# A change to a kernel

A Trainium2 kernel in Tile. Each change is traced through the code before it is run; then its result is given, and at the end why.

## The inputs

From the reference program:

~~~python
D_MODEL = 1024
BATCH = 1
SEQ = 256
DEPTH = 4
CTX_LEN = 256
GRID_W = 64
CHUNK = 64
EPS = 1e-6
N_MOD = 6
GDN_HEADS = 4
GDN_DK = 128
GDN_DV = 128
GDN_W = GDN_HEADS * GDN_DV
CONV_K = 3
RWKV_HEADS = 8
RWKV_N = 64
RWKV_W = RWKV_HEADS * RWKV_N
DECAY_LORA = 64
ICL_LORA = 64
GATE_LORA = 128
RWKV_GN_EPS = 64e-5
MLSTM_HEADS = 4
MLSTM_DQK = 64
MLSTM_DV = 128
MLSTM_QK_W = MLSTM_HEADS * MLSTM_DQK
MLSTM_V_W = MLSTM_HEADS * MLSTM_DV
N_BRANCH = 3
BRANCH_W = 512
GDN_COLS = 4 * GDN_W + 4 * GDN_HEADS
RWKV_COLS = 3 * RWKV_W + 2 * DECAY_LORA + 2 * ICL_LORA + GATE_LORA
MLSTM_COLS = 2 * MLSTM_QK_W + 2 * MLSTM_V_W + 4 * MLSTM_HEADS
GATE_COLS = N_BRANCH * D_MODEL
IN_COLS = GDN_COLS + RWKV_COLS + MLSTM_COLS + GATE_COLS
N_EXPERTS = 16
CAP_FACTOR = 2
MOE_D_FF = 512
kernel_name = "hybrid_gdn_rwkv7_mlstm_ec_moe_dit"
~~~

The reference program's inputs, by name, type and shape:

~~~text
x: float32 [1, 256, 1024]
c: float32 [1, 1024]
ctx: float32 [1, 256, 1024]
c_ctx: float32 [1024]
ada_w: float32 [4, 1024, 6144]
ada_b: float32 [4, 6144]
norm1_g: float32 [4, 1024]
norm2_g: float32 [4, 1024]
w_in: float32 [4, 1024, 8608]
gdn_conv: float32 [4, 3, 3, 1536]
gdn_a_log: float32 [4, 2, 4]
gdn_dt_bias: float32 [4, 2, 4]
gdn_norm_g: float32 [4, 128]
rwkv_mu: float32 [4, 1920]
rwkv_w0: float32 [4, 2, 512]
rwkv_w_up: float32 [4, 2, 64, 512]
rwkv_a0: float32 [4, 2, 512]
rwkv_a_up: float32 [4, 2, 64, 512]
rwkv_g_up: float32 [4, 128, 512]
rwkv_k_k: float32 [4, 512]
rwkv_k_a: float32 [4, 512]
rwkv_r_k: float32 [4, 8, 64]
rwkv_ln_g: float32 [4, 512]
rwkv_ln_b: float32 [4, 512]
mlstm_i_bias: float32 [4, 2, 4]
mlstm_f_bias: float32 [4, 2, 4]
mlstm_norm_g: float32 [4, 128]
w_branch: float32 [4, 3, 512, 1024]
w_out: float32 [4, 1024, 1024]
router_w: float32 [4, 1024, 16]
moe_w1: float32 [4, 16, 1024, 512]
moe_w3: float32 [4, 16, 1024, 512]
moe_w2: float32 [4, 16, 512, 1024]
final_g: float32 [1024]
~~~

## The kernel

This version passes the check below. Parts that the changes do not touch are left out, as marked.

~~~python
import math
from contextlib import ExitStack, contextmanager
import numpy as np
import concourse.bass as bass
import concourse.tile as tile
from concourse import mybir
from concourse._compat import with_exitstack
F32 = mybir.dt.float32
F32R = mybir.dt.float32r
U32 = mybir.dt.uint32
AF = mybir.ActivationFunctionType
ALU = mybir.AluOpType
AX = mybir.AxisListType
PSUM = bass.MemoryType.PSUM
DEPTH = 4
D = 1024
EPS = 1e-6
KAPPA = math.exp(-0.5)
N_W = 67
B_GQ, B_GK, B_GV, B_GZ = 0, 4, 8, 12
B_RR, B_RK, B_RV, B_RW, B_RA, B_RG = 16, 20, 24, 28, 29, 30
B_MQ, B_MK, B_MV, B_MO = 31, 33, 35, 39
B_GATE = 43
def _consts():
# ... lines 25 to 27 left out
    parts = {}
    parts["ident"] = np.eye(128)
    parts["ones"] = np.ones((128, 128))
    blk = (i[:, None] // 64) == (i[None] // 64)
# ... lines 32 to 60 left out
_COFF, _CARR = _consts()
_PSPEC = [("g1", 8), ("g2", 8), ("ada_b", 48), ("conv", 108), ("mu", 15), ("w0", 8), ("a0", 8),
# ... lines 63 to 67 left out
N_PAR = _o
N_MW = 24
BLK = 11.5
CH = 2
DT = BLK / 8 * 1.0
D_R, D_G, T_M = 160.0, 195.0, 650.0
T1 = 5
P_R, P_G, P_M = D_R * 2.6 / 240, D_G * 3.5 / 170, 8.0
SH = 0.0
LR, LG = 120.0, 100.0
IN_R = [[0, 1, 2]] + [[D_R * b - LR + 28 * i - SH for i in range(3)] for b in range(1, 4)]
IN_G = [[3, 4, 5, 6]] + [[D_G * h - LG + 28 * i - SH for i in range(4)] for h in range(1, 4)]
def _fill():
    due = [t for q in IN_R[1:] + IN_G[1:] for t in q]
    return [BLK * i - SH for i in range(int(1000 / BLK)) if not any(BLK * i - SH - BLK / 2 <= t < BLK * i - SH + BLK / 2 for t in due)]
FILL = _fill()
F0, F1 = 0.1, 1.0
SVB = 1
PL = 1
OFF, PS = 0.0, 1.0
SOL = 300.0
CVB = 2
FILL = [FILL[min(len(FILL) - 1, round((F0 + (F1 - F0) * i / 36) * len(FILL)))] for i in range(36)]
FM, MSK = 4, 0
AM0, AMS = 800.0, 0.0
N_PRE = 20
AD, AD0 = 180.0, 30.0
def _chan(a):
    return np.ascontiguousarray(a.reshape(-1, 128).T)
def _layout(i):
    L = DEPTH
# ... lines 99 to 103 left out
    G, R, M = 2064, 1920, 1552
# ... lines 105 to 116 left out
    par = []
# ... lines 118 to 125 left out
    row = np.stack([np.concatenate([i["gdn_a_log"][l].ravel(), i["gdn_dt_bias"][l].ravel(),
                                    i["mlstm_i_bias"][l].ravel(), i["mlstm_f_bias"][l].ravel()]) for l in range(L)])
# ... lines 128 to 132 left out
def tile_backbone(ctx: ExitStack, tc: tile.TileContext, A, out, dbg=None, depth=DEPTH):
    nc = tc.nc
    te, ve, se, gp, sy = nc.tensor, nc.vector, nc.scalar, nc.gpsimd, nc.sync
    dbg = dbg or {}
    cp = ctx.enter_context(tc.tile_pool(name="cp", bufs=1))
    sp = ctx.enter_context(tc.tile_pool(name="sp", bufs=2))
    bp = ctx.enter_context(tc.tile_pool(name="bp", bufs=3))
    wp = ctx.enter_context(tc.tile_pool(name="wp", bufs=1))
    mp = ctx.enter_context(tc.tile_pool(name="mp", bufs=1))
    pp = ctx.enter_context(tc.tile_pool(name="pp", bufs=1, space=PSUM))
    uid = [0]
    def nm(s):
        uid[0] += 1
        return f"{s}_{uid[0]}"
    BANKS = {'dm': 1, 'df': 1, 'ad': 1, 'ai': 2, 'ac': 1, 'bi': 2}
    def psum(tag):
        return pp.tile([128, 512], F32, tag=tag, bufs=BANKS[tag], name=nm(tag))
    alt = [0]
    def psd():
        alt[0] ^= 1
        return psum("df" if alt[0] else "dm")
    dp = ctx.enter_context(tc.tile_pool(name="dp", bufs=2, space=bass.MemoryType.DRAM))
    systems = {}
    for pi, ng in (("ai", 2), ("bi", 1)):
        systems[pi] = (dp.tile([ng, 2, 8, 4160], F32, tag="zi" + pi, bufs=1, name="zi" + pi),
                       dp.tile([2, ng, 2, 8, 4160], F32, tag="zo" + pi, bufs=1, name="zo" + pi))
    class Stream:
        def __init__(self, pool, pi, pc, nt2=4):
            self.pool, self.pi, self.pc, self.nt2 = pool, pi, pc, nt2
            self.t = None
            self.dram = systems.get(pi)
        def due(self, t, pace=0.0):
            self.t, self.pace = t, pace
            at(t)
        def spend(self, w):
            if self.t is not None:
                self.t += w * self.pace
                at(self.t)
        def mm(self, o, a, b, **kw):
            self.spend(max(0.05, math.prod(b.shape[1:]) * 4 / 2400))
            mm(o, a, b, **kw)
        def tr(self, o, i, d):
            self.spend(0.12)
            te.transpose(o, i, d)
        def mt(self, shape, tag, bufs=None, dt=F32):
            if tag == "t2":
                bufs = self.nt2
            return self.pool.tile([128] + list(shape), dt, tag=tag, name=nm(tag), **({"bufs": bufs} if bufs else {}))
        def psm(self):
            return psum(self.pi)
        def psc(self):
            return psum(self.pc)
    common = Stream(mp, "df", "df", 2)
    @contextmanager
    def scope(name, pi, pc, nt2=4):
        with tc.tile_pool(name=nm(name), bufs=1) as p:
            yield Stream(p, pi, pc, nt2)
    def big(dt=F32, shape=(8, 512)):
        return bp.tile([128] + list(shape), dt, tag="big", name=nm("big"))
    clock = {"base": 0}
    def at(t):
        tc.cur_priority = clock["base"] + int(max(t, 0) * 1000)
    mm = te.matmul
    def go_on():
        tc.cur_priority = clock["base"] - 50000
    def dump(name, ap):
        if name in dbg:
            sy.dma_start(dbg[name], ap)
    cst = cp.tile([128, _CARR.shape[1]], F32, name="cst")
    sy.dma_start(cst, A["const"])
    C = {k: cst[:, o:o + n] for k, (o, n) in _COFF.items()}
    ident = C["ident"]
    X = {}
    with tc.tile_pool(name="zero", bufs=1) as p0:
        zero = p0.tile([128, 1040], F32, name="zero")
# ... lines 208 to 212 left out
    fg = cp.tile([128, 8], F32, name="fg")
    sy.dma_start(fg, A["fg"])
    cT = cp.tile([128, 8, 2], F32, name="cT")
    sy.dma_start(cT, A["cT"])
    cs = cp.tile([128, 8, 32], F32, name="cs")
    ve.memset(cs, 0.0)
    cth = cp.tile([128, 8, 2], F32, name="cth")
    se.activation(cth, cT, AF.Tanh, scale=0.5)
    ve.tensor_scalar(cth, cth, 0.5, 0.5, ALU.mult, ALU.add)
    ve.tensor_tensor(cs[:, :, 0:2], cth, cT, ALU.mult)
    def load_layer_params(l):
        P = {}
        pt = sp.tile([128, N_PAR], F32, tag="par", name=nm("par"))
        sy.dma_start(pt, A["par"][l])
        for k, (o, n) in _POFF.items():
            P[k] = pt[:, o:o + n]
        rt = sp.tile([128, 32], F32, tag="row", name=nm("row"))
        sy.dma_start(rt, A["row"][l:l + 1, :].to_broadcast([128, 32]))
        P["row"] = rt
        return P
    def ada_begin(P):
        P["mod"] = sp.tile([128, 48, 2], F32, tag="mod", name=nm("mod"))
        P["der"] = sp.tile([128, 4, 8, 2], F32, tag="der", name=nm("der"))
    def ada(l, P, g, pool=None, bufs=1, t=None):
        mod, der = P["mod"], P["der"]
        ps = psum("ad")
        for k in range(8):
            if t is not None:
                at(t + AD / 8 * k)
            wt = (pool or wp).tile([128, 4, 512], F32, tag="adg", bufs=bufs, name=nm("adaw"))
            sy.dma_start(wt.rearrange("p j w -> p (j w)"), A["ada_w"][l, k * 128:(k + 1) * 128, g * 2048:(g + 1) * 2048])
            for j in range(4):
                mm(ps[32 * j:32 * j + 32, :], cs[:, k, :], wt[:, j, :], start=(k == 0), stop=(k == 7), tile_position=(0, 32 * j))
                if t is not None:
                    go_on()
        if t is not None:
            at(t + AD)
        sb = (pool or wp).tile([128, 512], F32, tag="ada", bufs=2, name=nm("adas"))
        se.copy(sb, ps)
        pt = psum("ad")
        for sl in range(4):
            te.transpose(pt[:, sl * 128:(sl + 1) * 128], sb[:, sl * 128:(sl + 1) * 128], ident)
        pv = pt.rearrange("p (sl j r) -> p sl j r", sl=4, j=4)[:, :, :, 0:2]
        mv = mod[:, g * 16:(g + 1) * 16, :].rearrange("p (j sl) s -> p sl j s", j=4)
# ... lines 257 to 266 left out
    class Squares:
        def __init__(self, z, c0=0):
            self.z, self.n = z, slice(c0, 512)
            self.acc = z.mt([512], "ssq")
        def add(self, k, x):
            self.last = self.acc if k == 0 else self.z.mt([512], "t2")
            se.activation(self.last[:, self.n], x[:, self.n], AF.Square)
            if 0 < k < 7:
                gp.tensor_tensor(self.acc[:, self.n], self.acc[:, self.n], self.last[:, self.n], ALU.add)
        def add_all(self, k, x, ps):
            sq = self.z.mt([512], "t2")
            se.activation(sq[:, self.n], x[:, self.n], AF.Square)
            mm(ps[:, self.n], C["ones"], sq[:, self.n], start=(k == 0), stop=(k == 7))
        def add_two(self, k, x, ps):
            sq = self.z.mt([512], *(("ys", 2) if k in (1, 3, 5) else ("t2",)))
            se.activation(sq[:, self.n], x[:, self.n], AF.Square)
            if k == 0:
                self.held, self.sent = [], 0
            if k < 6 and k % 2 == 0:
                self.first = sq
            elif k < 6:
                gp.tensor_tensor(self.first[:, self.n], self.first[:, self.n], sq[:, self.n], ALU.add)
                self.held.append(self.first)
            else:
                self.held.append(sq)
            while self.held and (k == 7 or k % 2 == 0 and k > 2 and len(self.held) > 1):
                mm(ps[:, self.n], C["ones"], self.held.pop(0)[:, self.n], start=(self.sent == 0), stop=(self.sent == 4))
                self.sent += 1
        def tokens(self, ps, tl):
            for q, a in enumerate((self.acc, self.last)):
                for t in range(tl, 4):
                    mm(ps[:, 4 * q + t:4 * q + t + 1], a[:, t * 128:(t + 1) * 128], C["ones"][:, 0:1], start=True, stop=True)
            return ps
    def rms_scale(z, ps, c0, tag="rstd"):
        r = z.mt([512], tag)
        se.activation(r[:, c0:], ps[:, c0:], AF.Ln, scale=1.0 / D, bias=C["eps"])
        se.activation(r[:, c0:], r[:, c0:], AF.Exp, scale=-0.5)
        return r
    def split(dst_hi, dst_lo, src, eng=ve):
        se.copy(dst_hi, src)
        eng.tensor_tensor(dst_lo, src, dst_hi.bitcast(F32), ALU.subtract)
    def load_w(src, nk, f="m"):
        out_ = []
        for k in range(0, nk, 4):
            raw = wp.tile([128, 4, 128], F32, tag="raw" + f, bufs=2, name=nm("wraw"))
            sy.dma_start(raw, src[:, k:k + 4, :])
            hi = wp.tile([128, 4, 128], F32R, tag="hi" + f, bufs=2, name=nm("whi"))
            lo = wp.tile([128, 4, 128], F32R, tag="lo" + f, bufs=2, name=nm("wlo"))
            split(hi, lo, raw, gp if PL else ve)
            out_.append((hi, lo))
        return out_
    def dense(ps, w, rh, rl, nk, c0=0, c1=512, t=None):
        n = 0
        for k0 in range(0, nk, CH):
            ks = range(k0, min(k0 + CH, nk))
            terms = [(ks[-1], 2)] + [(k, q) for k in ks for q in range(3) if (k, q) != (ks[-1], 2)]
            if t is not None:
                at(t + DT * k0)
            for k, q in terms:
# ... lines 326 to 329 left out
                n += 1
                if t is not None:
                    go_on()
    def tri_load(z, g, src):
        for p in range(2):
            sy.dma_start(z.dram[0][g, p, :, 0:4096].rearrange("q (r c) -> r q c", c=64), src(p))
    def tri_inverse(z, ng, sys):
        zi, zo = z.dram
        m = slice(0, 64 * ng)
        def blocks(t):
            return t.rearrange("g p q x -> (g p q x)").rearrange("(m x) -> m x", x=1040)[:, 0:1024].rearrange("m (r c) -> m r c", c=64)[:, :, 0:16]
        bt = z.mt([ng, 2, 16, 16], "Y")
        sol = bt[m, 1] if ng == 2 else z.mt([2, 16, 16], "Z")[m]
        bt, Xb = bt[m, 0, 0], bt[m, 0, 1]
        tr = "m r c -> m c r"
        sy.dma_start(bt, blocks(zi))
        md = [C[f"dir{d}"][m].bitcast(U32)[:, :, None].to_broadcast([64 * ng, 16, 16]) for d in range(2)]
        at(z.t - SOL)
        se.copy(Xb, bt)
        ve.copy_predicated(Xb, md[0], bt.rearrange(tr))
        gp.memset(Xb.rearrange("m r c -> m (r c)")[:, ::17], 1.0)
        for j in range(1, 15):
# ... lines 352 to 356 left out
        TU = [z.mt([2, 8, 64], "TU", ng) for _ in range(ng)]
        for w in range(2):
            xw, xo = (Xb, Xb.rearrange(tr)) if w == 0 else (Xb.rearrange(tr), Xb)
            se.copy(sol[:, w], xw)
            ve.copy_predicated(sol[:, w], md[1], xo)
            sy.dma_start(blocks(zo[w]), sol[:, w])
            for g in range(ng):
                for p in range(2):
                    sy.dma_start(TU[g][64 * p:64 * p + 64, w], zo[w, g, p, :, 0:4096].rearrange("q (r c) -> r q c", c=64))
        def products(lhs, rhs):
            ps = z.psm()
            for q in range(8):
                for p in range(2):
                    hp = slice(64 * p, 64 * p + 64)
                    z.mm(ps[hp, q * 64:q * 64 + 64], lhs(p, hp, q), rhs(p, hp, q), start=True, stop=True)
            return ps.rearrange("p (a b) -> p a b", a=8)
        at(z.t)
        T, U = [t[:, 0] for t in TU], [t[:, 1] for t in TU]
        pz = [products(lambda p, hp, q: sys(g, p, q), lambda p, hp, q: T[g][hp, q, :]) for g in range(ng)]
        Zt, Yt = z.mt([ng, 8, 64], "BK" if ng == 2 else "Z"), z.mt([ng, 8, 64], "Y")
        Z, Y = [[t[:, g] for g in range(ng)] for t in (Zt, Yt)]
# ... lines 378 to 380 left out
        for _ in range(3):
            py = [products(lambda p, hp, q: Z[g][hp, q, :], lambda p, hp, q: last[g][hp, q, :]) for g in range(ng)]
            for g in range(ng):
                ve.tensor_tensor(Y[g], py[g], U[g], ALU.add)
            last = Y
        return [(T[g], U[g], Y[g]) for g in range(ng)]
    def rsqrt_small(z, y, v, shape):
        iv = v.bitcast(mybir.dt.int32)
        iy = y.bitcast(mybir.dt.int32)
        ve.tensor_scalar(iy, iv, -0.5, float(0x5F3759DF), ALU.mult, ALU.add)
        t = z.mt(shape, "nw_t", 2)
        for _ in range(3):
            ve.scalar_tensor_tensor(t, y, -0.5, v, ALU.mult, ALU.mult)
            ve.tensor_tensor(t, t, y, ALU.mult)
            ve.scalar_tensor_tensor(y, t, 1.5, y, ALU.add, ALU.mult)
    def layer(l, P, last, ahead):
        mod, der = P["mod"], P["der"]
        oc = 256 if last else 0
        n = slice(oc, 512)
        def w_in(b, t, c0=0, f="m"):
            ps = psum("d" + f)
            at(t - 12)
            w = load_w(A["w_in"][l, b], 8, f)
            dense(ps, w, hh, hl, 8, c0, t=t)
            at(t + 8 * DT)
            return ps
        spill = [dp.tile([128, 4, 512], F32, tag=f"br{i}", name=nm("br")) for i in range(2)]
        gates = dp.tile([41, 128, 512], F32, tag="gates", name=nm("gates"))
        part = dp.tile([8, 128, 512], F32, tag="part", name=nm("part"))
        def gated(i, db, ab, th, f):
            sy.dma_start(th[:, n], gates[8 * i + db][:, n])
            pb = psum("d" + f)
            dense(pb, load_w(A["w_branch"][l, i, db], 4, f), ab[0], ab[1], 4, oc)
            ve.scalar_tensor_tensor(th[:, n], th[:, n], 1.0, pb[:, n], ALU.add, ALU.mult)
        def first_branch():
            def w2k(tag):
                return wp.tile([128, 512], F32, tag=tag, bufs=2, name=nm("mg"))
            ab = big(F32R, (2, 4, 512))
            for b in range(4):
                t = w2k("lom")
                sy.dma_start(t[:, n], spill[1][:, b, n])
                split(ab[:, 0, b, n], ab[:, 1, b, n], t[:, n], gp)
            for db in range(8):
                at(AM0 + AMS * db)
                th = w2k("rawm")
                gated(1, db, (ab[:, 0], ab[:, 1]), th, "f")
                sy.dma_start(part[db][:, n], th[:, n])
        def second_branch():
            ab = big(F32R, (2, 4, 512))
            for b in range(4):
                t = wp.tile([128, 512], F32, tag=("him", "lom")[b % 2], bufs=2, name=nm("mg"))
                sy.dma_start(t[:, n], spill[0][:, b, n])
                split(ab[:, 0, b, n], ab[:, 1, b, n], t[:, n])
            return [ab[:, q] for q in range(2)]
        def other_branches(z, gdn_):
            t2 = lambda: z.mt([512], "t2")
            mlstm_ = [X["m"][:, q] for q in range(2)]
            mh, ml = big(F32R), [t[:, q] for t in [z.mt([2, 512], "mw", N_MW, F32R) for _ in range(4)] for q in range(2)]
            for db in range(8):
                t1, th = t2(), t2() if db else wp.tile([128, 512], F32, tag="rawm", bufs=2, name=nm("mg"))
                gated(2, db, mlstm_, th, "f")
                gated(0, db, gdn_, t1, "m")
                ve.tensor_tensor(t1[:, n], t1[:, n], th[:, n], ALU.add)
                acc = t2()
                sy.dma_start(acc[:, n], part[db][:, n])
                ve.tensor_tensor(acc[:, n], acc[:, n], t1[:, n], ALU.add)
                split(mh[:, db, n], ml[db][:, n], acc[:, n])
                if l == 0 and "mg" in dbg:
                    sy.dma_start(dbg["mg"][:, db, :], acc)
            return mh, ml
        with scope("gdn", "bi", "bi", 2) as zg:
            with scope("rwkv", "ai", "ac", 3) as zr:
                xT = X["sb"]
                r = rms_scale(zr, X["ss"], 0, "adm")
                if l > 0:
                    X["dram"] = dp.tile([128, 8, 512], F32, tag="xd", name=nm("xd"))
                    sy.dma_start(X["dram"], xT)
                hh, hl = big(F32R), big(F32R)
                for k in range(8):
                    t = zr.mt([512], "t2")
                    cs_ = [slice(s * 256, s * 256 + 256) for s in range(2)]
                    for s, c in enumerate(cs_):
                        ve.scalar_tensor_tensor(t[:, c], xT[:, k, c], der[:, 0, k, s:s + 1], r[:, c], ALU.mult, ALU.mult)
                    for s, c in enumerate(cs_):
                        se.activation(hh[:, k, c], t[:, c], AF.Identity, bias=mod[:, k, s:s + 1])
                    if k % 2:
                        for s, c in enumerate(cs_):
                            ve.scalar_tensor_tensor(hl[:, k, c], t[:, c], mod[:, k, s:s + 1], hh[:, k, c].bitcast(F32), ALU.add, ALU.subtract)
                    else:
                        for s, c in enumerate(cs_):
                            se.activation(t[:, c], t[:, c], AF.Identity, bias=mod[:, k, s:s + 1])
                        gp.tensor_tensor(hl[:, k, :], t, hh[:, k, :].bitcast(F32), ALU.subtract)
                clock["base"] = tc.cur_priority + 100000
                todo = [(B_GATE + i, i) for i in (*range(8, 16), *range(8), *range(16, 24))] + [(B_MO + i, 24 + i) for i in range(4)]
                todo[FM:FM] = [(b + i, 28 + q + i) for b, q, m in ((B_MK, 0, 2), (B_MQ, 2, 2), (B_MV, 4, 4)) for i in range(m)]
                for t, (b, i) in zip(FILL, todo):
                    c0 = 0 if i in (28, 29, 32, 33, 34, 35) else oc
                    ps = w_in(b, t, c0, "f")
                    th = common.mt([512], "gt", 1)
                    if i < 28:
                        se.activation(th[:, c0:], ps[:, c0:], AF.Tanh, scale=0.5)
                    else:
                        se.activation(th[:, c0:], ps[:, c0:], AF.Copy, scale=0.125 if i in (30, 31) else 1.0)
                    sy.dma_start(gates[i][:, c0:], th[:, c0:])
                ahead()
                at(0)
                G = small_gates(zg, l, P, hh, hl)
                R = rwkv_begin(zr, l, P, w_in, oc, gates[40])
                pair = [rwkv_inputs(zr, l, 0, P, R, w_in, oc)]
                S = {}
                def rwkv(b):
                    rwkv_pair(zr, l, b, P, R, pair, S, spill[1], last, oc)
                head = [gdn_inputs(zg, l, 0, P, w_in, oc, gates), gdn_inputs(zg, l, 1, P, w_in, oc, gates)]
                def gdn(h):
                    gdn_head(zg, l, h, P, head[h], G, spill[0], oc, D_G * h)
# ... lines 496 to 499 left out
                head.append(gdn_inputs(zg, l, 2, P, w_in, oc, gates))
                pair.append(rwkv_inputs(zr, l, 2, P, R, w_in, oc))
                rwkv(1)
                gdn(1)
                head.append(gdn_inputs(zg, l, 3, P, w_in, oc, gates))
                pair.append(rwkv_inputs(zr, l, 3, P, R, w_in, oc))
                rwkv(2)
                gdn(2)
                rwkv(3)
            with scope("mlstm", "ai", "ac", 3) as zm:
                gdn(3)
                mlstm(zm, l, P, G, gates, oc, T_M, first_branch)
                at(1500)
                gdn_ = second_branch()
        with scope("moe", "ai", "bi") as z:
            W = Weights(z, l)
            rt = route_begin(z, l, P, last)
            mh, ml = other_branches(z, gdn_)
            xT = big()
            X["sb"] = xT
            ss = Squares(z, oc)
            for db in range(8):
                sy.dma_start(xT[:, db, n], X["dram"][:, db, n])
                po = psd()
                dense(po, load_w(A["w_out"][l, db], 8, "mf"[db % 2]), mh, ml, 8, oc)
                for s in range(1 if last else 0, 2):
                    cs_ = slice(s * 256, (s + 1) * 256)
                    ve.scalar_tensor_tensor(xT[:, db, cs_], po[:, cs_], der[:, 2, db, s:s + 1], xT[:, db, cs_], ALU.mult, ALU.add)
                ss.add(db, xT[:, db])
                rt["add"](db)
                W.ahead()
                W.ahead()
            if f"x1_{l}" in dbg:
                sy.dma_start(dbg[f"x1_{l}"], xT)
            moe(z, l, P, last, rt, ss, W)
        if f"x{l + 1}" in dbg:
            sy.dma_start(dbg[f"x{l + 1}"], xT)
    def small_gates(z, l, P, hh, hl):
        buf, o = z.mt([1024], "TU"), [0]
        def sc(*shape):
            o[0] += math.prod(shape)
            v = buf[:, o[0] - math.prod(shape):o[0]]
            return v.rearrange("p (a b) -> p a b", a=shape[0]) if len(shape) == 2 else v
        wsr = sc(8, 32)
        sy.dma_start(wsr, A["w_sm"][l])
        pss = z.psm()
        for k in range(0, 8, 2):
            for q in range(4):
                h = (hh, hl)[q // 2].bitcast(F32)
                z.mm(pss[32 * q:32 * q + 32, :], wsr[:, k + q % 2, :], h[:, k + q % 2, :], start=(k == 0), stop=(k == 6), tile_position=(0, 32 * q))
        pc = z.mt([512], "t2")
        se.copy(pc, pss)
        pt = z.psm()
        for t in range(4):
            z.tr(pt[:, t * 128:(t + 1) * 128], pc[:, t * 128:(t + 1) * 128], ident)
        sm = sc(4, 32)
        ptv = pt.rearrange("p (t q w) -> p t q w", t=4, q=4)
        ve.tensor_copy(sm, ptv[:, :, 0])
        for q in (1, 2, 3):
            ve.tensor_tensor(sm, sm, ptv[:, :, q], ALU.add)
        row = P["row"]
        def rowb(o):
            return row[:, None, o:o + 8].to_broadcast([128, 4, 8])
        xs = sc(4, 16)
        ve.tensor_tensor(xs[:, :, 0:8], sm[:, :, 8:16], rowb(8), ALU.add)
        ve.tensor_tensor(xs[:, :, 8:16], sm[:, :, 24:32], rowb(24), ALU.add)
        ve.tensor_scalar(xs[:, :, 8:16], xs[:, :, 8:16], -1.0, None, ALU.mult)
        xa = sc(4, 16)
        ve.scalar_tensor_tensor(xa, xs, -1.0, xs, ALU.mult, ALU.max)
        y = sc(4, 16)
        se.activation(y, xa, AF.Exp, scale=-1.0)
        w = sc(4, 16)
        ve.tensor_scalar(w, y, 2.0, None, ALU.add)
        ve.reciprocal(w, w)
        ve.tensor_tensor(w, w, y, ALU.mult)
        w2, sps = sc(4, 16), sc(4, 16)
        ve.tensor_tensor(w2, w, w, ALU.mult)
        ve.tensor_scalar(sps, w2, 1.0 / 17, 1.0 / 15, ALU.mult, ALU.add)
        for n in (13, 11, 9, 7, 5, 3, 1):
            ve.tensor_tensor(sps, sps, w2, ALU.mult)
            ve.tensor_scalar(sps, sps, 1.0 / n, None, ALU.add)
        ve.scalar_tensor_tensor(sps, sps, 2.0, w, ALU.mult, ALU.mult)
        ve.tensor_scalar(xs, xs, 0.0, None, ALU.max)
        ve.tensor_tensor(sps, sps, xs, ALU.add)
        ea = sc(8)
        se.activation(ea, row[:, 0:8], AF.Exp)
        G = {}
        G["gdec"] = gdec = common.mt([4, 8], "gdec")
        ve.scalar_tensor_tensor(gdec, sps[:, :, 0:8], -1.0, ea[:, None, :].to_broadcast([128, 4, 8]), ALU.mult, ALU.mult)
        G["beta"] = beta = common.mt([4, 8], "beta")
        se.activation(beta, sm[:, :, 0:8], AF.Tanh, scale=0.5)
        ve.tensor_scalar(beta, beta, 0.5, 0.5, ALU.mult, ALU.add)
        G["igt"] = igt = common.mt([4, 8], "igt")
        ve.tensor_tensor(igt, sm[:, :, 16:24], rowb(16), ALU.add)
        G["spf"] = spf = common.mt([4, 8], "spf")
        ve.tensor_copy(spf, sps[:, :, 8:16])
        pg = z.psm()
        for d, (ci, cr) in enumerate((("cle", "cgt"), ("cge", "clt"))):
            gd = gdec[:, :, d * 4:d * 4 + 4]
            z.mm(pg[:, 0 + 16 * d:16 + 16 * d], C[ci], gd, start=True, stop=True)
            z.mm(pg[:, 32 + 16 * d:48 + 16 * d], C[cr], gd, start=True, stop=True)
        for q in range(2):
            z.mm(pg[:, 64 + 32 * q:96 + 32 * q], C[f"h{q}"].to_broadcast([128, 128]), gdec, start=True, stop=True)
        eg = common.mt([128], "eg")
        se.activation(eg, pg[:, 0:128], AF.Exp)
# ... lines 605 to 608 left out
    def rwkv_begin(z, l, P, w_in, oc, sgdd):
# ... lines 610 to 613 left out
        def shift_mix(ps, rb, o, c0=0):
            p = z.mt([512], "cv", 1)
            se.copy(p[:, c0:], ps[:, c0:])
            se.activation(o[:, c0:], p[:, c0:], AF.Copy, scale=muc[:, 0, rb:rb + 1])
            def tap(q, dst, src):
                ve.scalar_tensor_tensor(dst, src, muc[:, 1 + q, rb:rb + 1], dst, ALU.mult, ALU.add)
# ... lines 620 to 646 left out
    def rwkv_inputs(z, l, b, P, R, w_in, oc):
        ws = R["ws"]
        kb, rb, vb, kds = (ws[:, q] for q in (0, 1, 2 + b % 2, 4 + b % 2))
        ups, gup = z.mt([2, 128], "ups"), z.mt([128], "gup")
        for t, wn in ((ups[:, 0, :], "w_up"), (ups[:, 1, :], "a_up"), (gup, "g_up")):
            sy.dma_start(t, A[wn][l, :, b * 128:(b + 1) * 128])
        for i, (o, w0_, q) in enumerate(((kb, B_RK, 4), (vb, B_RV, 8), (rb, B_RR, 0))):
            c0 = oc if q == 0 else 0
            ps = w_in(w0_ + b, IN_R[b][i], c0)
            R["shift_mix"](ps, q + b, o, c0)
        return dict(rb=rb, kb=kb, vb=vb, kds=kds, ups=ups, gup=gup)
    def rwkv_units(z, l, b, P, R, pair, units, last, oc, sts=(0, 1)):
        for st in sts:
            noy = last and st == 0
            z.due(D_R * (b - (0.4, 0.25)[st]), P_R * PS)
            units[b, st] = rwkv_unit(z, b, st, pair[b]["vb"], noy, rwkv_prep(z, b, st, P, R, pair[b], noy, oc))
    def rwkv_pair(z, l, b, P, R, pair, units, dst, last, oc):
        Y = R["ws"][:, 6]
        pr = pair[b]
        kds, gup, vb = pr["kds"], pr["gup"], pr["vb"]
# ... lines 667 to 676 left out
        S = None
        for st in range(2):
            z.due(D_R * (b + 0.4 + 0.15 * st), P_R * PS)
            S = rwkv_steps(z, st, un[st], inv[st], Y, S, last and st == 0)
            if b < 3 and st == 0:
                rwkv_units(z, l, b + 1, P, R, pair, units, last, oc, (0,))
        if b < 3:
            rwkv_units(z, l, b + 1, P, R, pair, units, last, oc, (1,))
        z.due(D_R * (b + 1), P_R * PS)
        n = slice(oc, 512)
        pc = z.psm()
        z.mm(pc[:, n], C["cent"], Y[:, n], start=True, stop=True)
        sq = z.mt([512], "t2")
        se.activation(sq[:, n], pc[:, n], AF.Square)
        pv_ = z.psm()
        z.mm(pv_[:, n], C["bones"], sq[:, n], start=True, stop=True)
# ... lines 693 to 695 left out
        yn = z.mt([512], "t2")
        ve.tensor_tensor(yn[:, n], pc[:, n], rk[:, n], ALU.mult)
        ve.tensor_scalar(yn[:, n], yn[:, n], P["ln_g"][:, b:b + 1], P["ln_b"][:, b:b + 1], ALU.mult, ALU.add)
        pb = z.psm()
# ... lines 700 to 708 left out
        sy.dma_start(dst[:, b, n], av[:, n])
        if l == 0 and "b" in dbg:
            sy.dma_start(dbg["b"][:, b, :], av)
    def rwkv_prep(z, b, st, P, R, pr, noy, oc):
        rb, kb, ups = pr["rb"], pr["kb"], pr["ups"]
# ... lines 714 to 727 left out
        AR, BK = z.mt([2, 4, 2, 64], "AR", 3), z.mt([2, 4, 2, 64], "BK")
        scl = z.mt([2, 4], "scl", 3)
        er0 = z.mt([2], "er0", 3)
        def c4(t):
            return t.rearrange("p (c w) -> p c w", c=4)
# ... lines 733 to 792 left out
    def ch(d, s):
        return s if d == 0 else 3 - s
    def rwkv_unit(z, b, st, vb, noy, prep):
# ... lines 796 to 799 left out
        for d in range(2):
            pss = [z.psm() for p in range(2)]
            for s in range(4):
                for p in range(2):
                    hp = slice(64 * p, 64 * p + 64)
                    c = ch(d, s)
                    z.mm(pss[p][:, s * 128:s * 128 + w_], BK[hp, d, c, :, :], AR[hp, d, c, 0:w_ // 64, :], start=True, stop=True)
            for p, ps in enumerate(pss):
                ve.tensor_tensor(M1[:, p, d, :, 0:w_], ps.rearrange("q (s w) -> q s w", s=4)[:, :, 0:w_],
                                 C[f"m1_{d}"][:, None, 0:w_].to_broadcast([128, 4, w_]), ALU.mult)
        BKt = z.mt([8, 128], "BKt", 2)
        UV = z.mt([2, 4, 2, 64], "UV", 2)
        for d in range(2):
            ps = z.psm()
            for s in range(4):
                z.tr(ps[:, s * 128:(s + 1) * 128], BK[:, d, ch(d, s), :, :].rearrange("p a b -> p (a b)"), ident)
            se.copy(BKt[:, d * 4:d * 4 + 4, :], ps.rearrange("q (s w) -> q s w", s=4))
        ps = z.psm()
        for c in range(4):
            z.tr(ps[0:64, c * 128:(c + 1) * 128], vb[:, t0 + c * 64:t0 + c * 64 + 64], ident)
        pv = ps[0:64, :].rearrange("q (s p w) -> q s p w", s=4, p=2)
        for p in range(2):
            vp = slice(64 - 64 * p, 128 - 64 * p)
            se.copy(UV[vp, 0, :, p, :], pv[:, :, p, :])
            ve.tensor_copy(UV[vp, 1, :, p, :], pv[:, ::-1, p, :])
        tri_load(z, st, lambda p: M1[64 * p:64 * p + 64, p].rearrange("r d s c -> r (d s) c")[:, :, 0:64])
        return dict(AR=AR, scl=scl, er0=er0, M1=M1, BKt=BKt, UV=UV)
    def rwkv_steps(z, st, un, inv, Y, S, noy):
        tk = slice(st * 256, st * 256 + 256)
        AR, scl, er0, M1, BKt, UV = (un[k] for k in ("AR", "scl", "er0", "M1", "BKt", "UV"))
        F, _, U = inv
        def c4(t):
            return t.rearrange("p (c w) -> p c w", c=4)
        Fv = F.rearrange("p (d s) w -> p d s w", d=2)
        X = None
        if S is not None:
            X = z.mt([2, 64], "X", 3)
            ve.tensor_tensor(X, S, er0[:, :, None].to_broadcast([128, 2, 64]), ALU.mult)
        for s in range(4):
            pu, begun = z.psc(), set()
            def mm1(o, p, a, b):
                z.mm(o, a, b, start=p not in begun, stop=True, skip_group_check=True)
                begun.add(p)
            lo_first = s < 2
            def po(d, hp):
                sl = d if lo_first else 1 - d
                return pu[hp, 384 + sl * 64:448 + sl * 64]
            rhs = Fv[:, :, s, :]
            if X is not None:
                for d in range(2):
                    for p in range(2):
# ... lines 851 to 864 left out
            ve.tensor_copy(UV[0:64, :, s, 0, :], puv[0:64])
            se.copy(UV[64:128, :, s, 1, :], puv[64:128])
            for d in range(2):
                q = d * 4 + s
# ... lines 869 to 871 left out
            if not noy:
# ... lines 873 to 879 left out
                if lo_first:
                    se.copy(yv, pyv)
                else:
                    ve.tensor_tensor(yv, yv, pyv, ALU.add)
            Xn = z.mt([2, 64], "X", 3)
            pxv = pu[:, 128:256].rearrange("p (d w) -> p d w", d=2)
            sb = scl[:, :, s:s + 1].to_broadcast([128, 2, 64])
            if X is not None:
                ve.tensor_tensor(Xn, pxv, X, ALU.add)
                ve.tensor_tensor(Xn, Xn, sb, ALU.mult)
            else:
                ve.tensor_tensor(Xn, pxv, sb, ALU.mult)
            X = Xn
        return X
    def gdn_inputs(z, l, h, P, w_in, oc, gates):
        cw = P["conv"].rearrange("p (b t) -> p b t", b=12)
        def conv(acc, cb, o, c0=0):
            ps = z.mt([512], "cv", CVB)
            se.copy(ps[:, c0:], acc[:, c0:])
            se.activation(o[:, c0:], ps[:, c0:], AF.Copy, scale=cw[:, cb, 4:5])
            def tap(t, dst, src):
                ve.scalar_tensor_tensor(dst, src, cw[:, cb, t:t + 1], dst, ALU.mult, ALU.add)
# ... lines 902 to 906 left out
            for a in range(3):
                for b in range(3):
                    if a == 1 and b == 1:
                        continue
                    r0, r1 = max(0, 1 - a), 4 - max(0, a - 1)
                    q0, q1 = max(0, 1 - b), 64 - max(0, b - 1)
                    tap(3 * a + b, ov[:, r0:r1, q0:q1], pv[:, r0 + a - 1:r1 + a - 1, q0 + b - 1:q1 + b - 1])
        KQ = z.mt([2, 8, 64], "KQ", 2)
        v2 = z.mt([512], "v2")
        for i, (w0_, cb, dst, c0) in enumerate(((B_GK, 4, KQ[:, 0], 0), (B_GV, 8, v2.rearrange("p (c w) -> p c w", c=8), 0), (B_GQ, 0, KQ[:, 1], oc))):
            ps = w_in(w0_ + h, IN_G[h][i], c0)
            o = z.mt([512], "cv", CVB)
            conv(ps, cb + h, o, c0)
            th = z.mt([512], "cv", CVB)
            se.activation(th[:, c0:], o[:, c0:], AF.Tanh, scale=0.5)
            k0 = c0 // 64
            ve.scalar_tensor_tensor(dst[:, k0:], th[:, c0:].rearrange("p (c w) -> p c w", w=64), 1.0,
                                    o[:, c0:].rearrange("p (c w) -> p c w", w=64), ALU.add, ALU.mult)
        n = slice(oc, 512)
# ... lines 926 to 931 left out
    def gdn_head(z, l, h, P, inputs, G, out_, oc, t):
        beta, gdec, eG, eR, eL = (G[k] for k in ("beta", "gdec", "eG", "eR", "eL"))
        KQ, v2, ztd = inputs
# ... lines 935 to 962 left out
        ve.tensor_scalar(rq, rs[:, 4:8], 0.5 * 128 ** -0.5, None, ALU.mult)
        Kt, Vt = z.mt([4, 128], "Kt"), z.mt([4, 128], "Vt")
        ps = z.psm()
        for t in range(4):
            z.tr(ps[:, t * 128:(t + 1) * 128], KQ[:, 0, 2 * t:2 * t + 2, :].rearrange("p c w -> p (c w)"), ident)
        se.copy(Kt, ps.rearrange("p (a b) -> p a b", a=4))
        ps = z.psm()
        for t in range(4):
            z.tr(ps[:, t * 128:(t + 1) * 128], v2[:, t * 128:(t + 1) * 128], ident)
        for t in range(4):
            se.activation(Vt[:, t, :], ps[:, t * 128:(t + 1) * 128], AF.Copy, scale=cV[:, t:t + 1])
# ... lines 974 to 993 left out
        N = z.mt([8, 64], "N")
# ... lines 995 to 1014 left out
        for s in range(8):
            wanted = s * 64 >= oc
            pv, pb = z.psc(), z.psm()
            first = Sg[0] is None
            for q in range(0 if first else 2 if wanted else 1):
                for d in range(2):
# ... lines 1021 to 1023 left out
            R = None
            if not first:
                R = z.mt([128], "R", 2)
# ... lines 1027 to 1031 left out
            for d in range(2):
                c = order[d][s]
                hp = slice(64 * (c % 2), 64 * (c % 2) + 64)
                z.mm(pw[hp], U[hp, d * 4 + c // 2, :], Vt[hp, c // 2, :] if R is None else R[hp], start=True, stop=True)
            v1, v2_ = z.mt([128], "v1"), z.mt([128], "v2g", 2)
            ve.tensor_scalar(v2_, pw, stp[:, s, 1:2], None, ALU.mult)
            if wanted:
                ve.tensor_scalar(v1, pw, stp[:, s, 0:1], None, ALU.mult)
            for d in range(2):
                c = order[d][s]
                t, p = c // 2, c % 2
                hp = slice(64 * p, 64 * p + 64)
                z.mm((pv, pb)[d][:, 256:384], Kt[hp, t, :], v2_[hp, :], start=True, stop=True)
            for d in range(2):
                c = order[d][s]
                t, p = c // 2, c % 2
                pS = (pv, pb)[d][:, 256:384]
                Sn = z.mt([128], "Sg", 4)
                if Sg[d] is None:
                    ve.tensor_copy(Sn, pS)
                else:
                    ve.scalar_tensor_tensor(Sn, Sg[d], eL[:, p, t, d, h:h + 1], pS, ALU.mult, ALU.add)
                Sg[d] = Sn
            if wanted:
# ... lines 1056 to 1060 left out
                if first:
                    se.copy(Ost[s // 4][:, s % 4, :], pb[:, 0:128])
                else:
                    ob = z.mt([128], "ob")
                    se.copy(ob, pb[:, 0:128])
                    ve.scalar_tensor_tensor(Ost[s // 4][:, s % 4, :], pv[:, 128:256], stp[:, s, 2:3], ob, ALU.mult, ALU.add)
        O = z.mt([4, 128], "Ds")
# ... lines 1068 to 1077 left out
        ss = z.mt([4], "ss")
# ... lines 1079 to 1088 left out
        pt = z.psm()
        for t in range(tl, 4):
            z.tr(pt[:, t * 128:(t + 1) * 128], O[:, t, :], ident)
        gh_ = z.mt([1], "ghalf", 2)
        ve.tensor_scalar(gh_, P["gng"], 0.5, None, ALU.mult)
# ... lines 1094 to 1096 left out
        sy.dma_start(out_[:, h, n], av[:, n])
        if l == 0 and "a" in dbg:
            sy.dma_start(dbg["a"][:, h, :], av)
    def mlstm(z, l, P, G, gates, oc, t, meanwhile):
# ... lines 1101 to 1109 left out
        for h in range(4):
# ... lines 1111 to 1113 left out
            for t in range(4):
                z.tr(pt[:, t * 128:(t + 1) * 128], vt[:, t * 128:(t + 1) * 128], ident)
            ve.tensor_copy(V1[:, :, h, 0:128], pt.rearrange("p (t w) -> p t w", t=4))
        Kt = z.mt([4, 256], "mKt")
        for b in range(2):
            ps = z.psm()
            for t in range(4):
                z.tr(ps[:, t * 128:(t + 1) * 128], kT[:, b, t * 128:(t + 1) * 128], ident)
            se.copy(Kt[:, :, b * 128:(b + 1) * 128], ps.rearrange("p (t w) -> p t w", t=4))
        H = z.mt([4, 4, 128], "mH")
        Md = dp.tile([2, 4, 512], F32, tag="Md", name=nm("Md"))
        qkd = dp.tile([4, 128, 4, 128], F32, tag="qkd", name=nm("qkd"))
# ... lines 1126 to 1132 left out
        for t in range(4):
            ts_ = slice(t * 128, (t + 1) * 128)
            for d in range(2):
                dr = slice(32 * d, 32 * d + 32)
                z.mm(pig[dr, ts_], igp[:, t, d, :], ident, start=True, stop=True, tile_position=(0, 32 * d))
                z.mm(pnb[dr, ts_], spp[:, t, d, :], C[f"mf_{d}"], start=True, stop=True, tile_position=(0, 32 * d))
        ar, nb = z.mt([512], "mar"), z.mt([512], "t2")
        se.copy(nb[rw], pnb[rw])
        ve.tensor_tensor(ar[rw], pig[rw], nb[rw], ALU.add)
        d0 = z.mt([512], "t2")
        gp.memset(d0[rw], 0.0)
        tiles = [[0, 1, 2, 3], [1, 0, 3, 2]]
        def ent(d, t):
            return t * 128 + 127 * d
        def ext(d, t):
            return t * 128 + 127 * (1 - d)
        mpv = z.mt([4], "mpv")
        gp.memset(mpv[rw], 0.0)
        M = z.mt([512], "mM")
# ... lines 1152 to 1169 left out
        for q in range(4):
# ... lines 1171 to 1183 left out
            if q == 1:
                el = z.mt([4], "mel")
                for d, dr in enumerate((r0, r1)):
                    ve.tensor_copy(el[dr], ev[dr, :, ext(d, 0)])
                sel = ident[rw, 0:64].rearrange("p (d x) -> p d x", d=2)[:, :, 0:4]
                ve.tensor_tensor(dg[rw], el[rw, None, :, None].to_broadcast([64, 2, 4, 4]), sel[:, :, None, :].to_broadcast([64, 2, 4, 4]), ALU.mult)
            if q % 2 == 0:
                ptk = z.psm()
            for t in range(4):
                o = q % 2 * 256 + t * 64
                z.tr(ptk[:, o:o + 64], src[rw, t * 128:(t + 1) * 128], ident[rw, rw])
            if q % 2:
                se.copy(tkm[:, q - 1:q + 1].rearrange("p q t d h -> p (q t) d h"),
                        ptk.rearrange("p (q d x) -> p q d x", q=8, d=2)[:, :, :, 0:4])
        pdc = z.psm()
# ... lines 1199 to 1203 left out
        ss = z.mt([4, 4], "mss")
        gp.memset(ss, 1.0)
        for d in range(2):
            PTt = []
            for h in range(4):
                hp = slice(64 * (h % 2), 64 * (h % 2) + 64)
                E = z.mt([4, 128], "t2")
# ... lines 1211 to 1216 left out
                if d == 0:
# ... lines 1218 to 1221 left out
                    qk = z.mt([4, 128], "t2")
                    se.copy(qk[:, tl:], pq[:, oc:].rearrange("p (t w) -> p t w", w=128))
                    sy.dma_start(qkd[h][:, tl:], qk[:, tl:])
                else:
# ... lines 1226 to 1230 left out
            for q in range(4):
                t = tiles[d][q]
                ts_ = slice(t * 128, (t + 1) * 128)
                if t >= tl:
                    for b in range(2):
# ... lines 1236 to 1240 left out
                        nd = z.mt([2, 129], ("mar", "mM")[b])
                        if Cs is not None:
                            p2 = z.psm()
                            for i in range(2):
# ... lines 1245 to 1247 left out
                        else:
                            se.copy(nd, p1v)
                        dn = z.mt([2], "mdn", 3)
                        ve.scalar_tensor_tensor(dn, nd[:, :, 128], -1.0, nd[:, :, 128], ALU.mult, ALU.max)
# ... lines 1252 to 1263 left out
                if q < 3:
                    Kw = z.mt([4, 64], "mKw", 1)
                    gp.tensor_tensor(Kw, Kt[:, t, :].rearrange("p (h w) -> p h w", h=4), tkm[:, 3, t, d, :, None].to_broadcast([128, 4, 64]), ALU.mult)
                    pC = z.psc()
                    for h in range(4):
# ... lines 1269 to 1271 left out
                    pcv = pC[:, 0:258].rearrange("p (b w) -> p b w", b=2)
                    if Cs is None:
                        se.copy(Cn, pcv)
                    else:
                        gp.tensor_tensor(Cn, Cs, dec[:, d, t, :, None].to_broadcast([128, 2, 129]), ALU.mult)
# ... lines 1277 to 1291 left out
        for h in range(4):
            th = go[h // 2][:, h % 2]
            sy.dma_start(th[:, n], gates[24 + h][:, n])
            ve.tensor_scalar(th[:, n], th[:, n], 1.0, gh_, ALU.add, ALU.mult)
        for h in range(4):
            pt = z.psm()
            for t in range(tl, 4):
                z.tr(pt[:, t * 128:(t + 1) * 128], H[:, t, h, :], ident)
            th = go[h // 2][:, h % 2]
            av = z.mt([512], "t2")
            ve.tensor_tensor(av[:, n], pt[:, n], th[:, n], ALU.mult)
            split(mb[:, 0, h, n], mb[:, 1, h, n], av[:, n])
            if l == 0 and "m" in dbg:
                sy.dma_start(dbg["m"][:, h, :], av)
    class Weights:
        def __init__(self, z, l):
            self.z, self.l, self.n, self.q = z, l, 0, []
        def ahead(self):
            if self.n < N_PRE:
                self.load()
# ... lines 1312 to 1324 left out
        def take(self):
            if not self.q:
                self.load()
            return self.q.pop(0)
    def route_begin(z, l, P, last):
# ... lines 1330 to 1342 left out
        for s in range(st0, 2):
            mm(ps[:, 16 * s:16 * s + 16], ident[0:2, s:s + 1].to_broadcast([2, 128]), shr[0:2], start=True, stop=True)
        ve.tensor_copy(sh[:, st0:], ps[:, 16 * st0:32].rearrange("p (s e) -> p s e", e=16))
        pl = psum("ac")
        def add(k):
            for s in range(st0, 2):
                mm(pl[32 * s:32 * s + 32, 0:256], rg[:, s, k, :], X["sb"][:, k, 256 * s:256 * s + 256], start=(k == 0), stop=(k == 7), tile_position=(0, 32 * s))
        return dict(pl=pl, sh=sh, add=add)
    def moe(z, l, P, last, rt, sums, W):
# ... lines 1352 to 1358 left out
        def w2k(tag, dt=F32, bufs=2):
            return wp.tile([128, 512], dt, tag=tag, bufs=bufs, name=nm("m" + tag))
        lT = z.mt([256], "lT")
        lp = slice(32 * st0, 64)
        se.copy(lT[lp], rt["pl"][lp, 0:256])
        pss = sums.tokens(psum("ai"), tl)
        vs, r = z.mt([4], "vs"), z.mt([4], "r")
        ve.memset(vs, 1.0)
        ve.tensor_scalar(vs[:, tl:], pss[:, tl:4], 1.0 / D, EPS, ALU.mult, ALU.add)
        ve.scalar_tensor_tensor(vs[:, tl:], pss[:, 4 + tl:8], 1.0 / D, vs[:, tl:], ALU.mult, ALU.add)
        rsqrt_small(z, r, vs, [4])
        lg = z.mt([4, 32], "lg")
        gp.memset(lg, 0.0)
        lgv = lg[:, tl:, 0:16]
        pt = psum("ai")
        for q in range(2):
            te.transpose(pt[:, 64 * q + 32 * st0:64 * q + 64], lT[lp, q * 128:(q + 1) * 128], ident[lp, lp])
        for s in range(st0, 2):
            ts_ = slice(2 * s, 2 * s + 2)
# ... lines 1378 to 1388 left out
        pp = z.psm()
        for t in range(tl, 4):
            rows = slice(32 * (t // 2), 32 * (t // 2) + 32)
            mm(pp[rows, t % 2 * 128:(t % 2 + 1) * 128], lg[:, t, :], ident, start=True, stop=True, tile_position=(0, 32 * (t // 2)))
        tok = {}
        banks = ["dm", "df", "bi", "ad", "bi", "dm", "df", "ac"]
        pairs = [("him", "lom"), ("hif", "lof"), ("him", "lom"), ("hif", "lof"), ("rawm", "rawf"), ("rawm", "rawf"), ("ada", "ada"), ("ssq", "gt")]
        for g in range(2):
            for t in range(tl, 4):
                i = 4 * g + t
                pt = psum(banks[i])
                for q in range(4):
                    te.transpose(pt[:, q * 128:(q + 1) * 128], xT[:, g * 4 + q, t * 128:(t + 1) * 128], ident)
                if i < 7:
                    hi, lo = (w2k(x, F32R) for x in pairs[i])
# ... lines 1404 to 1418 left out
        for q in range(2):
            te.transpose(pst[:, 64 * q + 32 * st0:64 * q + 64], wk[lp, q * 128:(q + 1) * 128], ident[lp, lp])
        sv = slice(32 * st0, 64)
        sel, stm = z.mt([2, 64], "sel"), z.mt([2, 64], "stm")
# ... lines 1423 to 1428 left out
        OH = z.mt([4, 512], "OH", dt=F32R)
# ... lines 1430 to 1460 left out
        for pr_ in range(8):
            e0 = 2 * pr_
            ab = []
            for wn in ("w1", "w3"):
                ps = psd()
                for kk in range(4):
                    if pr_ == 0 and wn == "w1" and kk < 3:
                        gather(0, range(2 * kk + 2, 2 * kk + 4))
                    wt = [W.take() for q in range(2)]
                    for k2 in range(2):
                        k = kk * 2 + k2
                        for q in range(2):
                            mm(ps[64 * q:64 * q + 64, :], xe[k // 4][:, k % 4, e0 + q, :],
                               wt[q][:, k2 * 512:(k2 + 1) * 512], start=(k == 0), stop=(k == 7))
                ab.append(ps)
            if pr_ == 0:
                gather(1, range(8))
            if pr_ < 6 and pr_ % 2 == 0:
                Ow = w2k("ada").rearrange("p (t q r c) -> p t q r c", t=4, q=2, r=2)
                for t in range(tl, 4):
# ... lines 1481 to 1483 left out
                    for r_ in range(2):
                        ve.tensor_tensor(Ow[:, t, :, r_ ^ s], ov[:, r_], av[:, r_, :, None].to_broadcast([128, 2, 32]), ALU.mult)
                pc = z.psm()
                for t in range(tl, 4):
                    te.transpose(pc[:, t * 128:(t + 1) * 128], Ow[:, t].rearrange("p q r c -> p (q r c)"), ident)
                Cm = w2k("ada", F32R)
                aff, af = z.mt([2], "aff"), z.mt([2, 2], "af", 2)
                ve.tensor_scalar(Cm[:, n], pc[:, n], 0.0, None, ALU.is_gt)
                ve.tensor_reduce(aff[:, st0:], pc[:, n].rearrange("p (s w) -> p s w", w=256), AX.X, ALU.add)
                for r_ in range(2):
                    for s in range(st0, 2):
                        ve.tensor_tensor(af[:, r_, s:s + 1], aff[:, s:s + 1], C["qd"][:, r_ ^ s:(r_ ^ s) + 1], ALU.mult)
            elif pr_ >= 6:
                Ow = w2k("ada").rearrange("p (t e c) -> p t e c", t=4, e=2)
                gp.memset(Ow, 0.0)
                for t in range(tl, 4):
                    o = 32 * ((t // 2) ^ (pr_ % 2))
                    ve.tensor_tensor(Ow[:, t, :, o:o + 32], OHf[:, t, e0 * 32:e0 * 32 + 64].rearrange("p (e c) -> p e c", e=2),
                                     lg[:, t, e0:e0 + 2, None].to_broadcast([128, 2, 32]), ALU.mult)
                pc = z.psm()
                for t in range(tl, 4):
                    te.transpose(pc[:, t * 128:(t + 1) * 128], Ow[:, t].rearrange("p e c -> p (e c)"), ident)
                Cm = w2k("ada", F32R)
                aff = z.mt([2], "aff")
                ve.tensor_scalar(Cm[:, n], pc[:, n], 0.0, None, ALU.is_gt)
                ve.tensor_reduce(aff[:, 0:1], pc[:, n], AX.X, ALU.add)
            th = z.mt([512], "t2")
# ... lines 1511 to 1572 left out
    LP = {0: load_layer_params(0)}
    ada_begin(LP[0])
    with tc.tile_pool(name="ada0", bufs=1) as p0:
# ... lines 1576 to 1580 left out
    def ahead(l):
        todo = [(0, 1), (0, 2)] if l == 0 else []
        if l + 1 < depth:
            LP[l + 1] = load_layer_params(l + 1)
            ada_begin(LP[l + 1])
            todo += [(l + 1, g) for g in range(3)]
        for i, (m, g) in enumerate(todo):
            ada(m, LP[m], g, t=AD0 + (1000 - AD0) * i / len(todo))
# ... lines 1589 to 1605 left out
_OUTS = [((1, 256, 1024), "float32")]
def kernel(**inputs):
# ... lines 1608 to 1613 left out
    for name, a in _layout(inputs).items():
        arrays[f"in_{name}_dram"] = a
        args[name] = nc.dram_tensor(f"in_{name}_dram", a.shape, _mybir.dt.from_np(a.dtype), kind="ExternalInput").ap()
    shape, dtype = _OUTS[0]
    o = nc.dram_tensor("out_0_dram", shape, _mybir.dt.from_np(np.dtype(dtype)), kind="ExternalOutput").ap()
# ... lines 1619 to 1623 left out
~~~

## The check

Each version is built for the chip and then run in the instruction-level simulator with its race detector on. The run must end, and the outputs must be finite and agree with the reference within bounds. A version can fail by a data race, a semaphore race, a deadlock, NaN or inf, wrong values, a read of memory that it has not written, or a refusal by the build. The simulator fills memory that was never written with NaN and refuses most reads of bytes that still belong to an earlier tile. Tile gives a tile its slot at its first write; tiles of one tag take their slots in the order in which the code first writes them, while other ready work may be reordered; a deadlock over slots is found when the kernel is built.

## Change 1, to the kernel above

~~~diff
--- before.py
+++ after.py
@@ -423,7 +423,7 @@
             for db in range(8):
                 at(AM0 + AMS * db)
                 th = w2k("rawm")
-                gated(1, db, (ab[:, 0], ab[:, 1]), th, "f")
+                gated(1, db, (ab[:, 0], ab[:, 1]), th, "fm"[db % 2])
                 sy.dma_start(part[db][:, n], th[:, n])
         def second_branch():
             ab = big(F32R, (2, 4, 512))
@@ -542,20 +542,21 @@
             return v.rearrange("p (a b) -> p a b", a=shape[0]) if len(shape) == 2 else v
         wsr = sc(8, 32)
         sy.dma_start(wsr, A["w_sm"][l])
+        wq = z.mt([1024], "TU").bitcast(F32R)[:, 0:512].rearrange("p (k w) -> p k w", k=8)
+        split(wq[:, :, 0:32], wq[:, :, 32:64], wsr)
         pss = z.psm()
-        for k in range(0, 8, 2):
-            for q in range(4):
-                h = (hh, hl)[q // 2].bitcast(F32)
-                z.mm(pss[32 * q:32 * q + 32, :], wsr[:, k + q % 2, :], h[:, k + q % 2, :], start=(k == 0), stop=(k == 6), tile_position=(0, 32 * q))
+        for k in range(8):
+            z.mm(pss[0:64, :], wq[:, k, :], hh[:, k, :], start=(k == 0), stop=(k == 7))
+            z.mm(pss[64:96, :], wq[:, k, 0:32], hl[:, k, :], start=(k == 0), stop=(k == 7), tile_position=(0, 64))
         pc = z.mt([512], "t2")
-        se.copy(pc, pss)
+        se.copy(pc[0:96], pss[0:96])
         pt = z.psm()
         for t in range(4):
-            z.tr(pt[:, t * 128:(t + 1) * 128], pc[:, t * 128:(t + 1) * 128], ident)
+            z.tr(pt[:, t * 128:t * 128 + 96], pc[0:96, t * 128:(t + 1) * 128], ident[0:96, 0:96])
         sm = sc(4, 32)
         ptv = pt.rearrange("p (t q w) -> p t q w", t=4, q=4)
         ve.tensor_copy(sm, ptv[:, :, 0])
-        for q in (1, 2, 3):
+        for q in (1, 2):
             ve.tensor_tensor(sm, sm, ptv[:, :, q], ALU.add)
         row = P["row"]
         def rowb(o):
~~~

### Trace

1. The diff, in order.
 - `first_branch`: the last argument of `gated` goes from "f" to `"fm"[db % 2]`. Odd db now uses PSUM tag "dm" and the weight tags rawm, him, lom, instead of "df", rawf, hif, lof.
 - `small_gates`: a new tile `wq` of tag "TU", 1024 fp32 per partition, viewed as F32R, first 512 elements as [128, 8, 64]; `split` fills its halves from `wsr`.
 - The matmul loop: 8 trips of two F32R products into `pss[0:64]` and `pss[64:96]`, in place of four fp32 products per pair of k.
 - The copy to `pc` and the transposes shrink from 128 to 96 partitions, with `ident[0:96, 0:96]`.
 - The sum takes q in (1, 2) instead of (1, 2, 3).

2. `first_branch`, slots. `th = w2k("rawm")` has 2 slots, and `load_w(..., 4, "m")` takes one `raw` of the same tag "rawm", since `tag="raw" + f`. First writes in code order for db = 0 to 3 are th0, th1, raw1, th2, th3, raw3. With slots A and B: th0 in A, th1 in B. Can raw1 wait for something that waits for it? It needs A, released once th0 has gone out by `sy.dma_start(part[0]...)`. th0 needs only the "f" weights and bank "df", so A comes free. th1 then needs raw1's product, which goes ahead. th2 takes A after `split` has read raw1; th3 takes B after th1 has been stored. The last trips, th6, th7, raw7, repeat the pattern: raw7 waits for th6 only. No cycle shows here.

3. `first_branch`, other tags. The `t = w2k("lom")` tiles are all split into `ab` before the first `gated`, so odd trips' `lo` tiles of tag "lom" follow finished readers. Bank "dm" has one slot and its reader is the `scalar_tensor_tensor` of the same `gated` call. Shapes match: [4, 128] and [512] are both 2048 bytes. Lines of `mlstm` around the call are left out; nothing printed contradicts this.

4. `small_gates`, the tile behind `wsr`. `buf, o = z.mt([1024], "TU"), [0]` is the backing for every `sc(...)`. `wsr = sc(8, 32)` is elements 0 to 255; its first write is `sy.dma_start(wsr, A["w_sm"][l])`, at which `buf` takes a TU slot. Later `sm = sc(4, 32)`, `xs`, `xa`, `y`, `w`, `w2`, `sps` and `ea` are parts of this same tile, so its accessors run on to at least `ve.tensor_copy(spf, sps[:, :, 8:16])`.

5. How many TU slots does this pool have? `G = small_gates(zg, ...)`, and zg comes from `scope("gdn", "bi", "bi", 2)`, whose pool is `tc.tile_pool(name=nm(name), bufs=1)`. `mt` passes bufs only if given, or for "t2". Both TU calls in `small_gates` give none, so one slot. Could another caller raise the tag's count? `tri_inverse` asks `z.mt([2, 8, 64], "TU", ng)`. For "bi" the DRAM system is built with ng = 1: `("ai", 2), ("bi", 1)`. In `blocks`, 1*2*8*4160 / 1040 = 64 rows, and `m = slice(0, 64 * ng)` matches only with ng = 1. So even there the count is 1. The call itself is in left-out lines, but the shapes fix its ng.

6. Follow the slot. `wq`'s first write is the `se.copy(dst_hi, src)` within `split(wq[:, :, 0:32], wq[:, :, 32:64], wsr)`. The only TU slot holds `buf`, so this write must wait for `buf`'s release, which depends on all accessors of `buf`. One of these accessors is that same copy, since its `src` is `wsr`, inside `buf`. The copy therefore waits for a release that waits for the copy.

7. Is there a way out by an early release or by reordering? The cycle is also longer: `ve.tensor_copy(sm, ptv[:, :, 0])` writes `buf` and needs `pt`, which needs `pc`, `pss` and the products that read `wq`. All of these lie after `wq`'s first write. Priority changes through `at` cannot help, because these are true dependencies. The first write of `buf` cannot be postponed behind `wq` either: tiles of one tag are first written in code order, and `wq` needs `wsr` as data. The allocation can never be granted, already at layer 0, and that is found when the kernel is built.

8. Remaining places, for an earlier refusal. `.bitcast(F32R)[:, 0:512].rearrange("p (k w) -> p k w", k=8)` gives w = 64, so the slices 0:32 and 32:64 fit `wsr`'s (8, 32). `split`'s subtraction has SBUF operands only, on VectorE, starting at partition 0. `z.mm(pss[0:64, :], wq[:, k, :], hh[:, k, :])` has K = 128, 64 stationary columns, 512 moving: one bank. The second product goes to partition 64 with `tile_position=(0, 64)`, which agrees with its output's start partition as the Trainium skill's TensorE page requires. That skill's PSUM page notes that float32r matmuls force the full col_grp, while clearing went by written quadrants; whether the builder rejects a column position for float32r is not stated there. This stays a lesser risk of a refusal.

9. Arithmetic, had it run. Rows 0-31 hold hi·hh, 32-63 lo·hh, 64-95 hi·hl; the two groups start in different quadrants (0, 1 against 2), so `start=True` of one does not clear the other. `pt[:, t*128 : t*128+96]` receives the 96 columns that `ptv[:, :, q]` with q = 0, 1, 2 reads, 32 each; columns 96 to 127 are no longer read. The `pc[0:96]` written is all that is transposed. The values would be close enough to the dropped lo·hl term's absence.

10. Weighing. The one-slot cycle in tag "TU" is certain on every schedule and arises in the first layer. The float32r column position is only possible, and nothing printed shows a refusal. The change to `first_branch` is harmless. The forecast is a deadlock over slots found at the build.

Verdict before the run: it deadlocks (chance of passing: 4 in 100).

### Result

The version deadlocked.

~~~text
DeadlockException: Deadlock detected!
Tile ss_1184_6043 (needed by I-6044, InstMemset from kernel.py::1080) is waiting for a slot of tag 'ss' of pool 'gdn_31' (bufs=1); all of that tag's slots are held by ss_871_4434.
Tile ghalf_1502_7678 (needed by I-7679, InstTensorScalarPtr from kernel.py::1094) is waiting for a slot of tag 'ghalf' of pool 'gdn_31' (bufs=2); all of that tag's slots are held by ghalf_1189_6069, ghalf_876_4460.
Tile gup_606_3063 (needed by I-3066, InstDMACopy from kernel.py::653) is waiting for a slot of tag 'gup' of pool 'rwkv_32' (bufs=1); all of that tag's slots are held by gup_433_2250.
Tile par_2819_13604 (needed by I-13605, InstDMACopy from kernel.py::226) is waiting for a slot of tag 'par' of pool 'sp' (bufs=2); all of that tag's slots are held by par_2_103, par_332_1713.
Tile row_2820_13606 (needed by I-13607, InstDMACopy from kernel.py::230) is waiting for a slot of tag 'row' of pool 'sp' (bufs=2); all of that tag's slots are held by row_333_1715, row_3_105.
Tile TU_392_2016 (needed by I-2017, InstTensorCopy from kernel.py::306) is waiting for a slot of tag 'TU' of pool 'gdn_31' (bufs=1); all of that tag's slots are held by TU_391_2014.
Tile ups_918_4671 (needed by I-4673, InstDMACopy from kernel.py::653) is waiting for a slot of tag 'ups' of pool 'rwkv_32' (bufs=1); all of that tag's slots are held by ups_605_3062.
Tile v2_499_2598 (needed by I-2706, InstTensorScalarPtr from kernel.py::924) is waiting for a slot of tag 'v2' of pool 'gdn_31' (bufs=1); all of that tag's slots are held by v2_459_2393.
Tile cv_528_2745 (needed by I-2746, InstTensorCopy from kernel.py::899) is waiting for a slot of tag 'cv' of pool 'gdn_31' (bufs=2); all of that tag's slots are held by cv_517_2690, cv_519_2704.
Tile dm_530_2761 (needed by I-2774, InstMatmult from kernel.py::329) is waiting for a slot of tag 'dm' of pool 'pp' (bufs=1); all of that tag's slots are held by dm_520_2707.
[cut]
~~~

## Trying a fix

Steps 4 to 7 already found it: the message's `TU_392_2016`, needed by I-2017 at kernel.py::306, is `wq`, and `TU_391_2014` is `buf`, holder of the one slot (bufs=1) of pool `gdn_31`. A repair can give `wq` another slot; it fits 2048-byte tag "t2", which has two.

~~~diff
--- before.py
+++ after.py
@@ -543,5 +543,5 @@
         wsr = sc(8, 32)
         sy.dma_start(wsr, A["w_sm"][l])
-        wq = z.mt([1024], "TU").bitcast(F32R)[:, 0:512].rearrange("p (k w) -> p k w", k=8)
+        wq = z.mt([8, 64], "t2", dt=F32R)
         split(wq[:, :, 0:32], wq[:, :, 32:64], wsr)
         pss = z.psm()
~~~

`wq` no longer waits for `buf`. It and `pc` are the first two "t2" tiles of `small_gates`, and the tag has two slots; 8 * 64 four-byte elements equal the [512] tiles, so no space is added. Later "t2" tiles wait only for the products or transposes. The remaining risk is that the deadlock hid a refusal of the float32r product at column position 64, which the build had not reached; it is real but the smaller chance. Chance of passing: 72 in 100.

The patched version was refused by the build.

~~~text
DOES NOT COMPILE: (Matmult: I-2021)Source Kernel "kernel:"File "kernel.py",line 173 [INTERNAL_ERROR] [NCC_IXCG864] ISA check failed
 6# 0x00005625A14AE59B in bin/walrus_driver
[cut]
~~~

### A second try, on top of the first

The first cause held: the deadlock is gone, and a fault that it hid shows. The build refuses Matmult I-2021, line 173, with NCC_IXCG864, an ISA check; the list is cut. Line 173 is likely the `mm` call inside `Stream.mm`. Counting from the first message, `wq` took 2016 and the hi copy 2017; the subtraction is then 2018, the tile `pss` 2019, the first product 2020, the second 2021. That is the change's F32R product into `pss[64:96]` at `tile_position=(0, 64)`; the column position likely breaks the check, step 8's lesser risk. The Trainium skill's PSUM page says float32r matmuls force the full col_grp. A repair must keep F32R and start every output at partition 0: both products accumulate into `pss[0:64]`, giving hi and lo rows against hh plus hl.

~~~diff
--- before.py
+++ after.py
@@ -547,16 +547,15 @@
         pss = z.psm()
         for k in range(8):
-            z.mm(pss[0:64, :], wq[:, k, :], hh[:, k, :], start=(k == 0), stop=(k == 7))
-            z.mm(pss[64:96, :], wq[:, k, 0:32], hl[:, k, :], start=(k == 0), stop=(k == 7), tile_position=(0, 64))
+            z.mm(pss[0:64, :], wq[:, k, :], hh[:, k, :], start=(k == 0), stop=False)
+            z.mm(pss[0:64, :], wq[:, k, :], hl[:, k, :], start=False, stop=(k == 7))
         pc = z.mt([512], "t2")
-        se.copy(pc[0:96], pss[0:96])
+        se.copy(pc[0:64], pss[0:64])
         pt = z.psm()
         for t in range(4):
-            z.tr(pt[:, t * 128:t * 128 + 96], pc[0:96, t * 128:(t + 1) * 128], ident[0:96, 0:96])
+            z.tr(pt[:, t * 128:t * 128 + 64], pc[0:64, t * 128:(t + 1) * 128], ident[0:64, 0:64])
         sm = sc(4, 32)
         ptv = pt.rearrange("p (t q w) -> p t q w", t=4, q=4)
         ve.tensor_copy(sm, ptv[:, :, 0])
-        for q in (1, 2):
-            ve.tensor_tensor(sm, sm, ptv[:, :, q], ALU.add)
+        ve.tensor_tensor(sm, sm, ptv[:, :, 1], ALU.add)
         row = P["row"]
         def rowb(o):
~~~

No F32R product of `small_gates` keeps a column position. One group of 16 products starts once and stops once in one bank; the 64 copied rows are the 64 transposed, and `ptv` blocks 0 and 1 are all that is read. The sum gains lo·hl, which the first form left out, so accuracy should not fall. The risk left is a refusal for another reason, such as 64 stationary columns, though I-2020 had the same shape and was not the one named. Chance of passing: 85 in 100.

The patched version passed the check.

The pass confirms that the patch cures both faults for the check; it was not run on a chip. It gives up the separate rows 64 to 95, keeps F32R and adds lo·hl. Column position and 32 stationary columns left together, so neither is proven alone as the cause. "A repair must keep F32R and start every output at partition 0" is too strong: the kernel before the change passed with fp32 products at column positions.

## Why change 1 failed

Two rules decide the case. First, a tile takes its slot at its first write and frees it after its last accessor, so under a tag with one slot a tile's first write cannot read the tile that holds the slot, nor be needed by a later access of it. That a slot is taken at the first write is in the check's text, and the one slot comes from `scope`, whose pool has bufs=1. Before the change, `small_gates` made a single "TU" tile and multiplied `wsr` directly.

Second, the tile framework's acceptance of a matmul is not the compiler's: the instruction's encoding is checked only after slots are granted, so the deadlock hid the refusal. The F32R product of 32 stationary columns at `tile_position=(0, 64)` is likely what was refused. The old products had column positions too, but read fp32 through `.bitcast(F32)`. Accumulating both F32R products at partition 0 avoids the question.

On a chip. The build stops while the instructions are being ordered, so no program exists and nothing reaches a chip.

The trace in hindsight. The forecast was right, by the real cause: steps 5 to 7 decided it.

Step 2 is false in "th0 needs only the "f" weights and bank "df"": `gated` also reads `gates[8 * i + db]` and `ab`, which is built from `spill[1]`. This does not disturb its conclusion. The change to `first_branch` remains in the patched version, which passed.

Step 3 rested partly on left-out lines of `mlstm`. Step 8's lesser risk was real: once the deadlock was gone, the build refused a matmul, likely the float32r product at `tile_position=(0, 64)`. Step 9's "close enough" was never run, since the patched version restores the lo·hl term.

To carry over. When a change adds a tile under a tag that another live tile of the same pool uses, count that tag's slots and check whether the new tile's first write is itself an access of the holder or must come before one; where this is so of the holder of every slot, the slot can never be granted. A deadlock also hides later refusals, so check separately any matmul whose dtype changes while it keeps a column position.
